# A change to a kernel

A Trainium2 kernel in raw Bass. Each change is traced through the code before it is run; then its result is given, and at the end why.

## The inputs

From the reference program:

~~~python
D_MODEL = 1024
BATCH = 1
SEQ = 512
DEPTH = 2
N_A_LAYERS = DEPTH // 2
N_B_LAYERS = DEPTH - N_A_LAYERS
GLA_HEADS = 4
GLA_DK = D_MODEL // 2 // GLA_HEADS
GLA_DV = D_MODEL // GLA_HEADS
GLA_GATE_RANK = 16
GLA_GATE_NORM = 16.0
GLA_CHUNK = 64
FOX_HEADS = 16
FOX_DH = D_MODEL // FOX_HEADS
FOX_BLOCK = 128
N_EXPERTS = 16
N_GROUPS = 4
EXPERTS_PER_GROUP = N_EXPERTS // N_GROUPS
TOP_K = 2
D_EXPERT = D_MODEL // 2
ALPHA = float((2 * DEPTH) ** 0.25)
BETA = float((8 * DEPTH) ** -0.25)
LN_EPS = 1e-5
RMS_EPS = 1e-6
kernel_name = "yoco_gla_fox_grouped_moe_deepnorm"
_drawn_inputs = setup_inputs
def setup_inputs(seed: int = 0) -> dict:
    key = jax.random.key(seed)
    ks = jax.random.split(key, 24)
    def nrm(k, shape, scale):
        return jax.random.normal(k, shape, jnp.float32) * scale
    HK = GLA_HEADS * GLA_DK
    HV = GLA_HEADS * GLA_DV
    FD = FOX_HEADS * FOX_DH
    s_in = D_MODEL ** -0.5
    x = nrm(ks[0], (BATCH, SEQ, D_MODEL), 1.0)
    gla_w_in = jnp.concatenate([
        nrm(ks[1], (N_A_LAYERS, D_MODEL, 2 * HK), s_in),
        nrm(ks[2], (N_A_LAYERS, D_MODEL, HV), s_in * BETA),
        nrm(ks[3], (N_A_LAYERS, D_MODEL, HV + GLA_GATE_RANK), s_in),
    ], axis=-1)
    gla_w_gk = nrm(ks[4], (N_A_LAYERS, GLA_GATE_RANK, HK), GLA_GATE_RANK ** -0.5)
    gla_b_gk = nrm(ks[5], (N_A_LAYERS, HK), 0.1)
    gla_norm_g = 1.0 + nrm(ks[6], (N_A_LAYERS, GLA_DV), 0.02)
    gla_w_out = nrm(ks[7], (N_A_LAYERS, HV, D_MODEL), (HV ** -0.5) * BETA)
    kv_w = jnp.concatenate([
        nrm(ks[8], (D_MODEL, FD), s_in),
        nrm(ks[9], (D_MODEL, FD), s_in * BETA),
        nrm(ks[10], (D_MODEL, FOX_HEADS), s_in),
    ], axis=-1)
    forget_bias = jax.random.uniform(ks[11], (FOX_HEADS,), jnp.float32, minval=1.0, maxval=4.0)
    fox_w_qg = nrm(ks[12], (N_B_LAYERS, D_MODEL, 2 * FD), s_in)
    fox_w_out = nrm(ks[13], (N_B_LAYERS, FD, D_MODEL), (FD ** -0.5) * BETA)
    router_w = nrm(ks[14], (D_MODEL, N_EXPERTS), s_in)
    router_bias = nrm(ks[15], (N_EXPERTS,), 0.01)
    moe_w_gate = nrm(ks[16], (DEPTH, N_EXPERTS, D_MODEL, D_EXPERT), s_in)
    moe_w_up = nrm(ks[17], (DEPTH, N_EXPERTS, D_MODEL, D_EXPERT), s_in)
    moe_w_down = nrm(ks[18], (DEPTH, N_EXPERTS, D_EXPERT, D_MODEL), (D_EXPERT ** -0.5) * BETA)
    ln_g = 1.0 + nrm(ks[19], (DEPTH, 2, D_MODEL), 0.02)
    ln_b = nrm(ks[20], (DEPTH, 2, D_MODEL), 0.02)
    return {"x": x, "gla_w_in": gla_w_in, "gla_w_gk": gla_w_gk, "gla_b_gk": gla_b_gk,
            "gla_norm_g": gla_norm_g, "gla_w_out": gla_w_out, "kv_w": kv_w,
            "forget_bias": forget_bias, "fox_w_qg": fox_w_qg, "fox_w_out": fox_w_out,
            "router_w": router_w, "router_bias": router_bias, "moe_w_gate": moe_w_gate,
            "moe_w_up": moe_w_up, "moe_w_down": moe_w_down, "ln_g": ln_g, "ln_b": ln_b}
def setup_inputs(seed=0):
    import zlib
    import numpy as np
    out = dict(_drawn_inputs(seed))
    spreads = {}
    factors = {'gla_norm_g': 2.938}
    for name, (base, spread) in spreads.items():
        noise = np.random.default_rng([zlib.crc32(name.encode()), seed]).standard_normal(out[name].shape)
        drawn = base * np.exp(spread * noise) if base else spread * noise
        out[name] = __import__('jax').numpy.asarray(drawn.astype(out[name].dtype))
    for name, factor in factors.items():
        out[name] = (out[name] * factor).astype(out[name].dtype)
    return out
~~~

## The kernel

This version passes the check below. Parts that the changes do not touch are left out, as marked.

~~~python
from contextlib import ExitStack
import concourse.bass as bass
from concourse import mybir
F32 = mybir.dt.float32
F32R = mybir.dt.float32r
BF16 = mybir.dt.bfloat16
I32 = mybir.dt.int32
U32 = mybir.dt.uint32
ALU = mybir.AluOpType
ACT = mybir.ActivationFunctionType
AX = mybir.AxisListType
P = 128
BANK = 512
class Steps:
    def __init__(self, sem):
        self.sem, self.n = sem, 0
    def mark(self, ins):
        self.n += 1
        ins.then_inc(self.sem, 1)
    def settle(self, eng):
        eng.wait_ge(self.sem, self.n)
def yoco_trunk(nc, x, gla_w_in, gla_w_gk, gla_b_gk, gla_norm_g, gla_w_out, kv_w, forget_bias, fox_w_qg,
               fox_w_out, router_w, router_bias, moe_w_gate, moe_w_up, moe_w_down, ln_g, ln_b, out):
    _, S, D = x.shape
    DEPTH, E, _, DE = moe_w_gate.shape
# ... lines 26 to 30 left out
    H_B = forget_bias.shape[0]
    DH = fox_w_out.shape[1] // H_B
# ... lines 33 to 35 left out
    T = S // P
    TABLES = 6
    K = D // P
    KE = DE // P
    CPT = P // CH
    ALPHA = float((2 * DEPTH) ** 0.25)
# ... lines 42 to 80 left out
        L, p = (0, n) if n < fox0 else (1, n - fox0)
        return L, p, 2 * p % PAIRED, (2 * p + 1) % PAIRED
    def released_for(n, high):
        L, p, lo_slot, hi_slot = mix_piece(n)
# ... lines 85 to 88 left out
    with ctx:
        def sb(name, shape, dt=F32):
            return ctx.enter_context(nc.sbuf_tensor(name, shape, dt))
        def sem(name):
            return ctx.enter_context(nc.semaphore(name))
# ... lines 94 to 96 left out
        H = sb("resid", [P, T, D])
# ... lines 98 to 107 left out
        one = sb("one", [P, 1])
        causal = sb("causal", [P, P])
        slot1 = sb("slot1", [P, P])
        rw = sb("rw", [P, K, 2, E], F32R)
# ... lines 112 to 121 left out
        ln_mv = sb("ln_mv", [P, T, 2])
        ln_bn = sb("ln_bn", [P, T, 2, 6])
        ln_r = sb("ln_r", [P, T, 3])
        half = sb("half", [P, T * H_A])
        tokv = sb("tokv", [P, TABLES, 2], U32)
        tokg = sb("tokg", [P, TABLES])
        cold_rows = sb("cold_rows", [P, 2], U32)
        cold_gate = sb("cold_gate", [P, 1])
        cold_rank = sb("cold_rank", [P, T])
# ... lines 131 to 137 stand in the diff
            for d in dims:
                n *= d
            v = arena[:, off:off + n]
            if len(dims) == 2:
                v = v.rearrange("p (a b) -> p a b", a=dims[0])
            if len(dims) == 3:
                v = v.rearrange("p (a b c) -> p a b c", a=dims[0], b=dims[1])
            return v
        ln_p = at(0, 2, D)
        q_a, k_a, gk = at(0, H_A, S), at(2048, H_A, S), at(4096, T, HK)
        mix = at(6144, T, HV)
        e_bc, k_inv, k_end = at(10240, 2, S), at(11264, 2, S), at(12288, 2, S)
        k_tok, att, states = at(13312, T, P), at(13824, T, P), at(14336, 2 * T, DV)
# ... lines 151 to 156 stand in the diff
        gate_a = at(10240, 2, BANK)
        decay_b = at(0, 2, 2, S)
        gate_b = at(2048, 2, S)
        prob = at(3072, 3, 2, S)
        prob_t = at(6144, 2, 4 * S).rearrange("p a (n q) -> p a n q", n=T)
        cumT = at(6144, S)
        kq = at(10240, 3, 2, S)
# ... lines 164 to 170 left out
        xg = at(2048, 2, D)
        Hp = at(2048, T, D)
        hid, silu = at(4096, BANK), at(4608, BANK)
        hidT, high_arena, xgT = hidT_r[:, :, :], high_r[:, :, :], xgT_r[:, :, :, :]
        yb = at(15744, 2, D)
        y_hi = nc.alloc_sbuf_tensor_at("y_hi", [P, 2, D], F32R, offset=arena_at + 4 * 15744)[:, :, :]
        y_lo = nc.alloc_sbuf_tensor_at("y_lo", [P, 2, D], F32R, offset=arena_at + 4 * 8192)[:, :, :]
        tokf, tokc, tile_base = at(18200, 2), at(18208, 2, T), at(18224, T)
        SCATTERED = E - 2
        SUM_BANKS = ((0, 1), (6, 7), (4, 5), (2, 3))
# ... lines 181 to 186 stand in the diff
        info = spare[:, 3 * BANK:3 * BANK + T * E * 4].rearrange("p (t e c) -> p t e c", t=T, c=4)
        rt = [at(14656 + 64 * n, T, E) for n in range(12)]
        rs = [at(14656 + 64 * 12 + 16 * n, T, GROUPS) for n in range(8)]
        rv = [at(14656 + 64 * 14 + 4 * n, T) for n in range(8)]
        total = at(14656 + 64 * 14 + 32, E)[0:1, :]
# ... lines 192 to 199 left out
        par_loaded, gkw_loaded = sem("par_loaded"), sem("gkw_loaded")
        consts = sem("consts")
        tp_done, tp_act, tp_dve = sem("tp_done"), sem("tp_act"), sem("tp_dve")
        proj_done = sem("proj_done")
        ev_act, ev_dve = sem("ev_act"), sem("ev_dve")
        dve_step, act_step, pool_step = sem("dve_step"), sem("act_step"), sem("pool_step")
        gr_done, gr_ev, z_done, z_min, z_abs, z_ln, gk_ready = (
            sem(n) for n in ("gr_done", "gr_ev", "z_done", "z_min", "z_abs", "z_ln", "gk_ready"))
        bc_done, bc_exp, decayed = sem("bc_done"), sem("bc_exp"), sem("decayed")
        kt_done, kt_ev, att_done, att_ev = sem("kt_done"), sem("kt_ev"), sem("att_done"), sem("att_ev")
        kv_done, st_done, o_done, o_ev, sq_done = (
            sem(n) for n in ("kv_done", "st_done", "o_done", "o_ev", "sq_done"))
        rms_in, rms_out, normed = sem("rms_in"), sem("rms_out"), sem("normed")
# ... lines 213 to 218 stand in the diff
        rt_logits, rt_in, rt_exp, rt_picked, rt_ranks, rt_ready = (
            sem(n) for n in ("rt_logits", "rt_in", "rt_exp", "rt_picked", "rt_ranks", "rt_ready"))
        rt_info, rt_total = sem("rt_info"), sem("rt_total")
        pads_clear = sem("pads_clear")
# ... lines 223 to 233 left out
        h_scaled, sums_begun = sem("h_scaled"), sem("sums_begun")
# ... lines 235 to 277 left out
        U_OUT = len(units)
        OUT_ORDER = ((0, 0), (0, 1), (1, 0), (1, 1), (0, 2), (1, 2), (0, 3), (1, 3))
        for p, t in OUT_ORDER:
            plan("ob", fox0 + 8 + p, (p, t), "dve")
        def unit_of(kind, blk):
            return next(u for u, x_ in enumerate(units) if x_[0] == kind and x_[2] == blk)
        def bank_of(u):
            if U_FOX <= u < U_PAIRS:
                return (7, 4, 5, 2, 3, 4, 5, 2)[u - U_FOX]
            return (u - U_PAIRS) % 2 if U_PAIRS <= u < U_OUT else 2 + u % 4
# ... lines 288 to 309 left out
        def taken(u):
            e = units[u][3]
            return (ev_act if e == "act" else ev_dve), sum(1 for x_ in units[:u + 1] if x_[3] == e)
# ... lines 313 to 317 left out
        TP_X, TP_MIX, TP_RT, TP_L0 = 0, [1], [2, 4], 3
# ... lines 319 to 324 left out
        def dealt(v, m):
            return v.rearrange("p (q m) -> p m q", m=m)
        def blocks(v, m):
            return v.rearrange("p (m q) -> p m q", m=m)
# ... lines 329 to 337 left out
        def _(sp):
            for t in range(T):
                sp.dma_start(H[:, t, :], x[0, t * P:(t + 1) * P, :]).then_inc(x_loaded[t], 16)
            def load(slot, src):
                dst = ring[:, slot, :].rearrange("p (k n) -> p k n", k=src.shape[1])
                sp.dma_start(dst, src).then_inc(w_loaded[slot], 16)
            def cols(w, c):
                return w[:, c * BANK:(c + 1) * BANK].rearrange("(k p) n -> p k n", p=P)
            def straight(n0, srcs):
                for m, src in enumerate(srcs):
                    n = n0 + m
                    if n == 1:
                        sp.wait_ge(par_loaded, 16 * 7)
                    if n == fox0:
                        load_sums(0)
                    if n in (fox0, fox0 + 1):
                        held = [m for m in range(HALVES) if half_slot(0, m)[0] == mix_piece(n)[2]]
                        sp.wait_ge(half_used, half_count(0, held[-1]))
# ... lines 356 to 361 stand in the diff
                    sp.wait_ge(done, 16 * (SCATTERED // 2) * (L + 1))
                for t in range(T):
                    sp.dma_start(H[:, t, :], sum_rows[t * P:(t + 1) * P, :]).then_inc(sums_loaded[t], 16)
            def experts(L):
                for n in range(HALVES):
                    kind, e = turns[n // 2]
                    h = n % 2
                    if n < 2:
                        sp.wait_ge(w_free, before_moe[L] - 2)
                    elif n < RAW_HALVES:
                        sp.wait_ge(w_free, before_moe[L])
                    else:
                        sp.wait_ge(half_used, half_count(L, n - RAW_HALVES))
# ... lines 375 to 387 left out
            for t in range(T):
                sp.wait_ge(ln_ready, 3 * T + t + 1)
                sp.dma_start(out[0][t * P:(t + 1) * P, :], H[:, t, :]).then_inc(stored, 16)
            sp.wait_ge(stored, 16 * T)
        @block.gpsimd
        def _(pool):
            own = Steps(pool_step)
# ... lines 395 to 399 left out
            def settle():
                pool.wait_ge(consts, n_const[0])
# ... lines 402 to 432 left out
            def inverse_deviation(N, t):
                pool.wait_ge(ln_stats, N * T + t + 1)
                pool.tensor_tensor(ln_r[:, t, 1:2], ln_r[:, t, 0:1], half[:, 0:1], ALU.pow).then_inc(ln_rstd, 1)
            def shift(t):
# ... lines 437 to 446 stand in the diff
            def load_ln(N):
                L, which = divmod(N, 2)
                for m, w in enumerate((ln_g, ln_b)):
                    pool.dma_start(ln_p[:, m, :], w[L, which:which + 1, :].to_broadcast([P, D])
                                   ).then_inc(lnp_loaded, 16)
            def gather(dst, rows, done):
                pool.sem_inc(moves, 1)
                pool.indirect_dma_start(out=dst, out_offset=None, in_=h_rows,
                                        in_offset=bass.IndirectOffsetOnAxis(ap=rows, axis=0),
                                        bounds_check=last_row, oob_is_err=False).then_inc(done, 16)
            def scatter(src, rows, done):
                pool.sem_inc(moves, 1)
                pool.indirect_dma_start(out=sum_rows, out_offset=bass.IndirectOffsetOnAxis(ap=rows, axis=0),
                                        in_=src, in_offset=None, bounds_check=last_row, oob_is_err=False,
                                        compute_op=ALU.add).then_inc(done, 16)
            def experts(L):
# ... lines 463 to 472 stand in the diff
                    if e == 2:
                        pool.wait_ge(xt_done, 2 * (E * L + 1))
                    gather(xg[:, e % 2, :], tokv[:, e, 0:1], gathered[e % 2])
# ... lines 476 to 514 left out
                for t in range(T):
                    if L == 0 and t < 2:
                        for q in (2 * t, 2 * t + 1):
                            pool.wait_ge(w_high, CHUNKS * fox0 + q + 1)
                            w, high, low = split_chunk(fox0, q)
                            pool.tensor_tensor(low, w, high.bitcast(F32), ALU.subtract).then_inc(w_low, 1)
# ... lines 521 to 533 left out
            pool.wait_ge(ln_ready, 2 * T)
# ... lines 535 to 549 left out
        def _(pe):
            def transpose_tile(turn, t, src):
                for kk in range(2):
                    if turn != TP_X:
                        pe.wait_ge(tp_dve, 2 * (4 * turn + t) - 1 + kk)
                    elif t == T - 1:
                        pe.wait_ge(tp_dve, 1 + kk)
                    for j in range(4):
                        mm = pe.transpose(ps[:, turn_bank(turn, t, kk), j * P:(j + 1) * P],
                                          src[:, t, (4 * kk + j) * P:(4 * kk + j + 1) * P], ident[:, :])
                    mm.then_inc(tp_done, 1)
# ... lines 561 to 566 left out
            def unit(u, frees=0, ks=range(K)):
                kind, piece, blk, _ = units[u]
                if ks[0] == 0 and bank_before(u) is not None:
                    pe.wait_ge(*taken(bank_before(u)))
                o = ps[:, bank_of(u), :]
                _, _, lo_slot, hi_slot = mix_piece(piece)
                w_hi, w_lo = (ring_r[:, slot, :].rearrange("p (k n) -> p k n", k=K)
                              for slot in (hi_slot, lo_slot))
                first = u == 0 or all(x_[1] != piece for x_ in units[:u])
                for k in ks:
                    if first and k % (K // CHUNKS) == 0:
                        pe.wait_ge(w_low, CHUNKS * piece + k // (K // CHUNKS) + 1)
                    if kind in ("qa", "ka", "qb", "kb", "gb"):
                        f = slice(blk % 4 * P, (blk % 4 + 1) * P)
                        mm = products(o, (w_hi[:, k, f], w_lo[:, k, f]), hT_block(k, slice(0, S)), k)
                    elif kind == "ob":
                        t = blk[1]
                        if u == U_OUT:
                            pe.wait_ge(o_low, k + 1)
                        left = pair_high(k)[:, t * P:(t + 1) * P], o_lo[:, t, k * P:(k + 1) * P]
                        mm = products(o, left, (w_hi[:, k, :], w_lo[:, k, :]), k)
                    else:
                        t = blk[1]
                        mm = products(o, hT_block(k, slice(t * P, (t + 1) * P)), (w_hi[:, k, :], w_lo[:, k, :]), k)
                if ks[-1] == K - 1:
                    mm.then_inc(proj_done, 1)
                    if frees:
                        if u == U_FOX + T - 1:
                            pe.wait_ge(*taken(U_FOX))
                        marker(frees)
            def marker(frees):
                pe.matmul(ps[:, 7, BANK - 2:BANK], ident[:, :], ident[:, 0:2], start=True, stop=True
                          ).then_inc(w_free, frees)
            def narrow(t, w):
                n = 2 * w.shape[3]
                for k in range(K):
                    for m, part in enumerate(hT_block(k, slice(t * P, (t + 1) * P))):
                        mm = pe.matmul(ps[:, 6, t * n:(t + 1) * n], part,
                                       w[:, k, :, :].rearrange("p a n -> p (a n)"),
                                       start=k == 0 and m == 0, stop=k == K - 1 and m == 1)
                return mm
            def tail(L):
                u0, src, _, _ = tails[L]
                for s in range(T):
                    if s == T - 1:
                        pe.wait_ge(o_ev, 4 * H_A)
                    unit(u0 + s, frees=1 if s == T - 1 else 0)
                for s in range(T + 1):
                    if s < T:
                        unit(u0 + T + s, frees=1 if s == T - 1 else 0)
# ... lines 617 to 637 stand in the diff
                    for s in range(t + 1):
                        before = upto_b if s == t else ones_b
                        pe.matmul(ps[:, 6, t * E:(t + 1) * E], before[:, :], picked_b[:, s, :],
# ... lines 641 to 645 left out
            def experts(L):
# ... lines 647 to 656 left out
                def turn_rows(src, done):
                    for kk in range(2):
# ... lines 659 to 661 left out
                        mm.then_inc(done, 1)
# ... lines 663 to 668 left out
                def wide(o, left, kind, e):
                    for h in range(2):
# ... lines 671 to 673 left out
                        for m in range(K // 2):
                            k = h * (K // 2) + m
                            rows = slice(k * P, (k + 1) * P)
                            mm = products(o, (left[:, 0, rows], left[:, 1, rows]), (high[:, m, :], low[:, m, :]), k)
                        mm.then_inc(half_used, 1)
                def down(e):
                    for h in range(2):
# ... lines 681 to 683 left out
                        for m in range(KE // 2):
                            k = h * (KE // 2) + m
                            rows = slice(k * P, (k + 1) * P)
# ... lines 687 to 797 left out
            pe.wait_ge(tp_dve, 2 * T)
# ... lines 799 to 801 left out
            for u in range(2 * H_A):
                unit(u, frees=1 if u % H_A == H_A - 1 else 0)
                if 1 <= u <= T:
                    t = u - 1
                    if t == 0:
                        pe.wait_ge(par_loaded, 16 * 7)
                        pe.wait_ge(gr_ev, 2)
                    else:
                        pe.wait_ge(z_abs, t)
# ... lines 811 to 819 left out
            def chunk_states(h, t):
                if t == 0:
                    if h == 0:
                        pe.wait_ge(*taken(U_GLA_TAIL - 2))
                        pe.wait_ge(*taken(U_GLA_TAIL - 1))
# ... lines 825 to 833 left out
                                   k_tok[c * CH:(c + 1) * CH, t, :],
                                   mix[c * CH:(c + 1) * CH, t, h * DV:(h + 1) * DV], start=True, stop=True)
                mm.then_inc(kv_done, 1)
# ... lines 837 to 842 stand in the diff
                               stop=False, skip_group_check=True)
                for c in range(CPT):
                    n = CPT * t + c
                    if n:
                        mm = pe.matmul(ps[c * CH:(c + 1) * CH, 6 + t % 2, 0:DV],
                                       q_a[:, h, n * CH:(n + 1) * CH], states[:, n, :],
                                       start=False, stop=True, skip_group_check=True)
# ... lines 850 to 855 stand in the diff
                b = h % 2
                pe.wait_ge(decayed, 3 * (h + 1))
                if h:
                    pe.wait_ge(kt_ev, h)
                else:
                    pe.wait_ge(*taken(U_GLA_TAIL - 4))
                    pe.wait_ge(*taken(U_GLA_TAIL - 3))
# ... lines 863 to 881 left out
            for s in range(T + 1):
                if s < T:
                    pe.wait_ge(ln_ready, T + s + 1)
                    transpose_tile(TP_L0, s, H)
                if s >= 1:
                    pe.wait_ge(tp_dve, 2 * (4 * TP_L0 + s))
# ... lines 888 to 901 left out
            def scores(s):
                p, i = divmod(s, T)
                if i == 0:
                    pe.wait_ge(*taken(unit_of("kb", p)))
                    pe.wait_ge(*taken(unit_of("qb", p)))
                for a in range(2):
                    if s:
                        pe.wait_ge(sc_min, 2 * (s - 1) + a + 1)
                    rows = slice(a * DH, (a + 1) * DH)
                    pe.matmul(ps[:, SCORE + a, 0:(i + 1) * P], kq[rows, p % 3, 1, i * P:(i + 1) * P],
                              kq[rows, p % 3, 0, 0:(i + 1) * P], start=True, stop=True).then_inc(sc_done, 1)
# ... lines 913 to 937 left out
            for s in (ev_act, ev_dve):
                pe.wait_ge(s, sum(1 for x_ in units[:U_PAIRS] if x_[3] == ("act" if s is ev_act else "dve")))
            for s in range(STEPS + 2):
# ... lines 941 to 943 left out
                    turn(s - 2)
                for u, h in step_halves[s]:
# ... lines 946 to 955 stand in the diff
        def _(act):
            own = Steps(act_step)
            w_in = gla_w_in[0]
            raw = [narrow_raw[:, m, :].rearrange("p (k n) -> p k n", k=K) for m in range(3)]
            act.dma_start(raw[0], w_in[:, 2 * HK + 2 * HV:].rearrange("(k p) n -> p k n", p=P)
                          ).then_inc(gkw_loaded, 16)
# ... lines 962 to 968 stand in the diff
                          ).then_inc(par_loaded, 16)
            act.dma_start(raw[2], kv_w[:, 2 * D:].rearrange("(k p) n -> p k n", p=P)).then_inc(par_loaded, 16)
            def split_narrow(m):
                if m == 0:
                    act.wait_ge(gkw_loaded, 16)
                else:
                    act.wait_ge(par_loaded, 16 * 7)
                if m == 2:
                    act.wait_ge(gr_done, 1)
                act.copy((gkf, rw, gkf)[m][:, :, 0, :], raw[m]).then_inc(par_high, 1)
# ... lines 979 to 987 left out
            def take_tile(turn, t):
                for kk in range(2):
                    act.wait_ge(tp_done, 8 * turn + 2 * t + kk + 1)
                    act.copy(hT_hi[:, 4 * kk:4 * kk + 4, t * P:(t + 1) * P],
                             ps[:, turn_bank(turn, t, kk), :].rearrange("p (k n) -> p k n", k=4)).then_inc(tp_act, 1)
            def take(u):
# ... lines 994 to 996 left out
                act.wait_ge(proj_done, u + 1)
# ... lines 998 to 1004 left out
                elif kind == "qb":
                    if blk >= 3:
                        act.wait_ge(sc_done, 8 * (blk - 2))
                    ins = act.mul(kq[:, blk % 3, 1, :], src, -float(DH) ** -0.5)
                elif kind == "gb":
                    if blk >= 2:
                        act.wait_ge(o_gated, blk - 1)
                    ins = act.activation(gate_b[:, blk % 2, :], src, ACT.Tanh, scale=0.5)
                ins.then_inc(ev_act, 1)
# ... lines 1014 to 1020 stand in the diff
                def gate_unit(m):
                    u = u0 + m
                    act.wait_ge(proj_done, u + 1)
# ... lines 1024 to 1029 left out
                for s in range(T + 1):
                    if s < T:
                        gate_unit(T + s)
                    if s >= 1:
                        take_tile(TP_MIX[L], s - 1)
# ... lines 1035 to 1038 left out
            def router(L):
                act.wait_ge(rt_in, L + 1)
                act.activation(rt[1], rt[0], ACT.Exp).then_inc(rt_exp, 1)
# ... lines 1042 to 1047 stand in the diff
                act.wait_ge(half_loaded[n % RAW_HALVES], 16 * (HALVES // RAW_HALVES * L + n // RAW_HALVES + 1))
                if n >= HIGH_HALVES:
                    act.wait_ge(half_used, half_count(L, n - HIGH_HALVES))
                elif n >= 4:
                    act.wait_ge(rt_logits, L + 1)
                elif n >= 2:
# ... lines 1054 to 1056 left out
            def experts(L):
# ... lines 1058 to 1060 left out
                def take_rows(e):
                    for kk in range(2):
                        act.wait_ge(xt_done, 2 * (E * L + e) + kk + 1)
                        act.copy(xgT[:, e % 2, 0, kk * BANK:(kk + 1) * BANK], ps[:, kk, :]).then_inc(xt_high, 1)
# ... lines 1065 to 1068 left out
                for t in range(T):
                    act.wait_ge(h_scaled, T * L + t + 1)
                    act.dma_start(sum_rows[t * P:(t + 1) * P, :], H[:, t, :]).then_inc(sums_begun, 16)
# ... lines 1072 to 1264 left out
        def _(dve):
            own = Steps(dve_step)
            def do(ins):
                own.mark(ins)
                own.settle(dve)
            def split_narrow(m):
                w = (gkf, rw, gkf)[m]
                dve.wait_ge(par_high, m + 1)
                dve.tensor_tensor(w[:, :, 1, :], narrow_raw[:, m, :].rearrange("p (k n) -> p k n", k=K),
                                  w[:, :, 0, :].bitcast(F32), ALU.subtract).then_inc(par_low, 1)
            def split(n, chunks=range(CHUNKS)):
                for q in chunks:
                    dve.wait_ge(w_high, CHUNKS * n + q + 1)
                    w, high, low = split_chunk(n, q)
                    dve.tensor_tensor(low, w, high.bitcast(F32), ALU.subtract).then_inc(w_low, 1)
            def low_half(L, n):
                dve.wait_ge(half_high, half_count(L, n))
                w, high, low = half_views(L, n)
                dve.tensor_tensor(low, w, high.bitcast(F32), ALU.subtract).then_inc(half_low, 1)
            def take_tile(turn, t):
                for kk in range(2):
                    dve.wait_ge(tp_act, 2 * (4 * turn + t) + kk + 1)
                    block = slice(4 * kk, 4 * kk + 4), slice(t * P, (t + 1) * P)
                    dve.tensor_tensor(hT_lo[:, block[0], block[1]],
                                      ps[:, turn_bank(turn, t, kk), :].rearrange("p (k n) -> p k n", k=4),
                                      hT_hi[:, block[0], block[1]].bitcast(F32), ALU.subtract).then_inc(tp_dve, 1)
            def take(u):
# ... lines 1292 to 1294 left out
                dve.wait_ge(proj_done, u + 1)
# ... lines 1296 to 1298 left out
                elif kind == "va":
                    ins = dve.tensor_copy(mix[:, blk[1], blk[0] * BANK:(blk[0] + 1) * BANK], src)
                elif kind == "vb":
                    ins = dve.tensor_copy(v_b[:, blk[1], blk[0] * BANK:(blk[0] + 1) * BANK], src)
                elif kind == "kb":
                    if blk >= 3:
# ... lines 1305 to 1314 stand in the diff
                dve.wait_ge(lnp_loaded, 32 * (N + 1))
                ins = dve.scalar_tensor_tensor(out=H[:, t, :], in0=H[:, t, :], scalar=ln_mv[:, t, 0:1],
                                               in1=ln_p[:, 0, :], op0=ALU.subtract, op1=ALU.mult)
                if N == 2 * DEPTH - 1:
                    ins.then_inc(ln_centred, 1)
                else:
                    do(ins)
            def scale(N, t):
                dve.wait_ge(ln_rstd, N * T + t + 1)
                if N % 2:
                    dst, src, shift = H[:, t, :], H[:, t, :], ln_p[:, 1, :]
                else:
                    dst, src, shift = (blocks(Hp[:, t, :], K), dealt(H[:, t, :], K),
                                       dealt(ln_p[:, 1, :], K))
                dve.scalar_tensor_tensor(out=dst, in0=src, scalar=ln_r[:, t, 1:2], in1=shift,
                                         op0=ALU.mult, op1=ALU.add).then_inc(ln_ready, 1)
            def tail(L):
                u0, src, gate, _ = tails[L]
                out_piece = units[u0 + 8][1]
                def gate_heads(m):
                    p, t = units[u0 + m][2]
                    dve.wait_ge(*taken(u0 + m))
                    v = src[:, t, p * BANK:(p + 1) * BANK]
                    dve.tensor_tensor(v, v, gate[:, m % 2, :], ALU.mult).then_inc(gated, 1)
# ... lines 1339 to 1341 left out
                for s in range(T + 1):
                    if s < T:
                        gate_heads(T + s)
# ... lines 1345 to 1368 stand in the diff
                def each_t(v, n):
                    return v.unsqueeze(1).to_broadcast([P, T, n])
# ... lines 1371 to 1378 stand in the diff
                do(dve.tensor_reduce(rv[1], rt[1], AX.X, ALU.add))
                do(dve.reciprocal(rv[2], rv[1]))
                scores, sel = rt[2], rt[3]
                do(dve.tensor_tensor(scores, rt[1], over_e(rv[2]), ALU.mult))
                do(dve.tensor_tensor(sel, scores, each_t(rbias[:, :], E), ALU.add))
# ... lines 1384 to 1411 left out
                dve.tensor_tensor(picked_b[:, :, :], rt[5], rt[7], ALU.add).then_inc(rt_picked, 1)
# ... lines 1413 to 1446 left out
            def experts(L):
# ... lines 1448 to 1535 left out
                with dve.If(most > P):
                    with dve.Fori(0, E) as e:
                        n_rows = dve.value_load(counts[0:1, bass.ds(e, 1)], min_val=0, max_val=S)
                        with dve.If(n_rows > P):
# ... lines 1540 to 1542 left out
                            with dve.Fori(0, 3) as m:
# ... lines 1544 to 1566 left out
                                dve.tensor_copy(cyb[:, BANK:2 * BANK], ps[:, 5, :]).then_inc(c_yd, 1)
# ... lines 1568 to 1575 left out
                N = 2 * L + 1
                def add_sums(t):
                    dve.wait_ge(sums_loaded[t], 16 * (L + 1))
                    dve.wait_ge(summed, T * L + t + 1)
                    for p in range(2):
                        hp = H[:, t, p * BANK:(p + 1) * BANK]
# ... lines 1582 to 1602 left out
            def take_logits(t):
                dve.wait_ge(z_done, t + 1)
                dve.tensor_scalar(gk[:, t, :], ps[:, 6, :], 0.0, None, ALU.min).then_inc(z_min, 1)
# ... lines 1606 to 1625 left out
            for t in range(T):
                dve.wait_ge(z_ln, t + 1)
                dve.tensor_tensor(gk[:, t, :], gk[:, t, :], z_t[:, t, :], ALU.subtract).then_inc(gk_ready, 1)
# ... lines 1629 to 1635 stand in the diff
                dve.scalar_tensor_tensor(out=q_a[:, h, :], in0=q_a[:, h, :], scalar=float(DK) ** -0.5,
                                         in1=e_bc[:, b, :], op0=ALU.mult, op1=ALU.mult).then_inc(decayed, 1)
                for v in (k_inv, k_end):
                    dve.tensor_tensor(v[:, b, :], v[:, b, :], k_a[:, h, :], ALU.mult).then_inc(decayed, 1)
            dve.wait_ge(*taken(H_A - 1))
            dve.wait_ge(*taken(2 * H_A - 1))
            dve.wait_ge(consts, 17)
            dve.wait_ge(par_loaded, 16 * 7)
            decay(0)
            take(U_GLA_TAIL - 2)
            for h in range(H_A):
# ... lines 1647 to 1652 left out
                for n in range(2 * T - 1):
# ... lines 1654 to 1659 left out
                    else:
                        dve.wait_ge(st_done, 7 * h + n)
                        last = n * CH + CH - 1
                        dve.scalar_tensor_tensor(out=states[:, n + 1, :], in0=states[:, n, :],
                                                 scalar=e_bc[:, b, last:last + 1], in1=kv,
                                                 op0=ALU.mult, op1=ALU.add).then_inc(st_done, 1)
# ... lines 1666 to 1669 left out
            dve.tensor_scalar(ssq, ssq, 1.0 / DV, RMS_EPS, ALU.mult, ALU.add).then_inc(rms_in, 1)
# ... lines 1671 to 1684 left out
            halves = ps[:, 6, 0:2 * T * H_B].rearrange("p (t a h) -> p t a h", t=T, a=2)
# ... lines 1686 to 1689 left out
            dve.tensor_tensor(f_log, f_log, f_tmp, ALU.subtract).then_inc(f_ready, 1)
# ... lines 1691 to 1694 left out
            def part_low(p):
                dve.wait_ge(o_high, p + 1)
                dve.tensor_tensor(pair_tokens(o_lo, p), pair_tokens(v_b, p),
                                  pair_high(p).bitcast(F32).rearrange("p (t n) -> p t n", t=T),
                                  ALU.subtract).then_inc(o_low, 1)
            def gate_pair(p):
                dve.wait_ge(*taken(unit_of("gb", p)))
                dve.wait_ge(pv_ev, p + 1)
                v = pair_tokens(v_b, p)
                dve.scalar_tensor_tensor(out=v, in0=gate_b[:, p % 2, :].rearrange("p (t n) -> p t n", t=T), scalar=1.0,
                                         in1=v, op0=ALU.add, op1=ALU.mult).then_inc(o_gated, 1)
            take(U_PAIRS)
            take(U_PAIRS + 1)
            for s in range(STEPS + 3):
                for u in ended[s - 1] if s else ():
                    take(u)
                if s < STEPS:
                    p, i = divmod(s, T)
                    w = (i + 1) * P
                    for a in range(2):
                        dve.wait_ge(sc_done, 2 * s + a + 1)
                        diag = ps[:, SCORE + a, i * P:(i + 1) * P]
                        dve.tensor_tensor(diag, diag, causal[:, :], ALU.subtract).then_inc(sc_masked, 1)
# ... lines 1718 to 1727 left out
                if 1 <= s <= STEPS:
# ... lines 1729 to 1732 left out
                    for a in range(2):
                        v = prob[:, r % 3, a, 0:w]
                        dve.tensor_scalar(v, v, rinv[:, 2 * r + a:2 * r + a + 1], None, ALU.mult).then_inc(p_norm, 1)
# ... lines 1736 to 1742 left out
            for p in range(HEADS_P):
                if gate_step[p] >= STEPS + 3:
                    gate_pair(p)
# ... lines 1746 to 1768 stand in the diff
    T = ranks.shape[1]
    for s in range(T):
        ins = dve.tensor_scalar(dst[:, s * P:(s + 1) * P], slot1[:, :], ranks[:, s, e:e + 1], None, ALU.is_equal)
    ins.then_inc(done, 1)
_INS = ["x", "gla_w_in", "gla_w_gk", "gla_b_gk", "gla_norm_g", "gla_w_out", "kv_w", "forget_bias", "fox_w_qg",
        "fox_w_out", "router_w", "router_bias", "moe_w_gate", "moe_w_up", "moe_w_down", "ln_g", "ln_b"]
_OUTS = [((1, 512, 1024), "float32")]
def kernel(**inputs):
# ... lines 1777 to 1782 left out
    for name in _INS:
        a = _np.ascontiguousarray(inputs[name])
        arrays[f"in_{name}_dram"] = a
        args.append(nc.dram_tensor(f"in_{name}_dram", a.shape, _mybir.dt.from_np(a.dtype), kind="ExternalInput").ap())
    for i, (shape, dtype) in enumerate(_OUTS):
        dt = _mybir.dt.from_np(_np.dtype(dtype))
        args.append(nc.dram_tensor(f"out_{i}_dram", shape, dt, kind="ExternalOutput").ap())
# ... lines 1790 to 1792 left out
~~~

## The check

Each version is built for the chip and then run in the instruction-level simulator with its race detector on. The run must end, and the outputs must be finite and agree with the reference within bounds. A version can fail by a data race, a semaphore race, a deadlock, NaN or inf, wrong values, a read of memory that it has not written, or a refusal by the build. The simulator fills memory that was never written with NaN and refuses most reads of bytes that still belong to an earlier tile. The race detector takes semaphore waits and drains, with what follows from them, as order. Queue order serves between TensorE's matmuls and transposes, except in the row-tile case below; on another engine it does not order a compute instruction's write after an earlier compute instruction's read, whatever the distance. It also counts as data races, when nothing orders them, two engines on one PSUM bank and 32-partition quadrant, reads included; two matmuls from different row tiles of one tiling mode into one bank and quadrant; and two Pool instructions in which different Q7 cores both read or both write the same 16 partitions, the cores being counted from each operand's start partition. A wait on an engine's compute instruction covers its earlier compute instructions. Most reads of SBUF or PSUM bytes last written under another tensor's name are refused, padding included.

## Change 1, to the kernel above

~~~diff
--- before.py
+++ after.py
@@ -131,7 +131,7 @@
         upto_b = sb("upto_b", [P, P], BF16)
         ones_b = sb("ones_b", [P, P], BF16)
         picked_b = sb("picked_b", [P, T, E], BF16)
-        ranks = sb("ranks", [P, T, E])
+        shift_logits = sb("shift_logits", [P, DEPTH, E])
         ps = ctx.enter_context(nc.psum_tensor("ps", [P, 8, BANK], F32))
         def at(off, *dims):
             n = 1
@@ -151,6 +151,9 @@
         gr_in, wgk = at(16384, S)[0:RANK + 1, :], at(16896, HK)[0:RANK + 1, :]
         normg = at(17536, DV)
         narrow_raw = at(10240, 3, K * E)
+        shift_w = at(10240 + 3 * K * E, K, E)
+        shift_col = at(10240 + 4 * K * E, DEPTH, K)
+        shift_prod = at(10240 + 5 * K * E, K, DEPTH, E)
         ssq = at(17792, T * H_A)
         rms = at(17808, T * H_A)
         squares = at(17824, DV)
@@ -181,6 +184,7 @@
         cxg, chid, csilu, chidT = at(2048, D), at(4096, BANK), at(4608, BANK), at(5120, BANK)
         cxgT, cyb = at(6144, D), at(7168, D)
         dummy = at(18000, P)
+        ranks = at(17792, T, E)
         spare = hT_hi[:, :, :].rearrange("p k s -> p (k s)")
         onehot = spare[:, 0:2 * BANK].rearrange("p (a n) -> p a n", a=2)
         coneh = spare[:, 2 * BANK:3 * BANK]
@@ -213,6 +217,9 @@
         gated = sem("gated")
         lnp_loaded = sem("lnp_loaded")
         ln_stats, ln_rstd, ln_ready = sem("ln_stats"), sem("ln_rstd"), sem("ln_ready")
+        shift_loaded, shift_in, shift_done, shift_ready = (
+            sem("shift_" + n) for n in ("loaded", "in", "done", "ready"))
+        rows_centred, row_scaled = sem("rows_centred"), sem("row_scaled")
         ln_centred, ln_scaled = sem("ln_centred"), sem("ln_scaled")
         h_stored = sem("h_stored")
         counted = sem("counted")
@@ -356,6 +363,11 @@
                     if released_for(n, False):
                         sp.wait_ge(w_free, released_for(n, False))
                     load(mix_piece(n)[2], src)
+                    if n == 3:
+                        sp.dma_start(shift_w, router_w.rearrange("(q k) n -> q k n", q=P)).then_inc(shift_loaded, 16)
+                        for L in range(DEPTH):
+                            sp.dma_start(shift_col[:, L, :], ln_b[L, 0:1, :].rearrange("a (q k) -> q (a k)", q=P)
+                                         ).then_inc(shift_loaded, 16)
             def load_sums(L):
                 sp.wait_ge(cold_end, L + 1)
                 for done in scattered:
@@ -437,10 +449,20 @@
                 pool.wait_ge(lnp_loaded, 64 * DEPTH)
                 pool.wait_ge(ln_scaled, t + 1)
                 pool.tensor_tensor(H[:, t, :], H[:, t, :], ln_p[:, 1, :], ALU.add).then_inc(ln_ready, 1)
+            def clear_pads(L):
+                pool.wait_ge(h_stored, 64 * L + 48)
+                pool.wait_ge(h_scaled, T * L + 2)
+                for n in range(2):
+                    pool.memset(xg[:, n, :], 0.0).then_inc(pads_clear, 1)
             def layer_norm_rows(N):
                 for s in range(T + 1):
                     if s < T:
                         inverse_deviation(N, s)
+                    if s == T:
+                        clear_pads(N // 2)
+                        pool.wait_ge(row_scaled, N // 2 + 1)
+                        rows = blocks(Hp[:, T - 1, :], K)
+                        pool.tensor_tensor(rows, rows, dealt(ln_p[:, 1, :], K), ALU.add).then_inc(ln_ready, 1)
                     if s >= 1:
                         pool.wait_ge(ln_ready, N * T + s)
                         pool.dma_start(h_rows[(s - 1) * P:s * P, :], Hp[:, s - 1, :]).then_inc(h_stored, 16)
@@ -463,10 +485,6 @@
                 if L == 0:
                     pool.dma_start(dummy[0:1, :], x[0, 0:1, 0:P]).then_inc(c_sca, 16)
                 pool.wait_ge(h_stored, 64 * (L + 1))
-                pool.wait_ge(h_scaled, T * L + 2)
-                pool.wait_ge(tp_done, 8 * TP_RT[L] + 4)
-                for n in range(2):
-                    pool.memset(xg[:, n, :], 0.0).then_inc(pads_clear, 1)
                 pool.wait_ge(pads_clear, 2 * (L + 1))
                 for e in range(3):
                     pool.wait_ge(tbl_ev, 2 * (E * L + e + 1))
@@ -617,21 +635,24 @@
                     if s >= 1:
                         pe.wait_ge(gated, 8 * L + T + s)
                         transpose_tile(TP_MIX[L], s - 1, src)
-                for s in range(T + 2):
-                    if s < T:
-                        pe.wait_ge(tp_dve, 2 * (4 * TP_MIX[L] + s + 1))
-                        unit(u0 + 8 + 2 * s)
-                        unit(u0 + 9 + 2 * s, frees=2 if s == T - 1 else 0)
-                    logits(L, s)
-            def logits(L, s):
-                if s >= 2:
-                    pe.wait_ge(tp_dve, 2 * (4 * TP_RT[L] + s - 1))
-                    mm = narrow(s - 2, rw)
-                    if s == T + 1:
-                        mm.then_inc(rt_logits, 1)
-                if 1 <= s <= T:
-                    pe.wait_ge(ln_ready, 2 * L * T + s)
-                    transpose_tile(TP_RT[L], s - 1, Hp)
+                for t in range(T):
+                    pe.wait_ge(tp_dve, 2 * (4 * TP_MIX[L] + t + 1))
+                    unit(u0 + 8 + 2 * t)
+                    if t >= 1:
+                        turn_centred(L, t - 1)
+                    unit(u0 + 9 + 2 * t, frees=2 if t == T - 1 else 0)
+                    if t >= 1:
+                        logits(L, t - 1)
+                turn_centred(L, T - 1)
+                logits(L, T - 1)
+            def turn_centred(L, t):
+                pe.wait_ge(rows_centred, T * L + t + 1)
+                transpose_tile(TP_RT[L], t, H)
+            def logits(L, t):
+                pe.wait_ge(tp_dve, 2 * (4 * TP_RT[L] + t + 1))
+                mm = narrow(t, rw)
+                if t == T - 1:
+                    mm.then_inc(rt_logits, 1)
             def router(L):
                 pe.wait_ge(rt_picked, L + 1)
                 for t in range(T):
@@ -837,6 +858,8 @@
             def head_output(h, t):
                 if 4 * h + t >= 2:
                     pe.wait_ge(o_ev, 4 * h + t - 1)
+                elif t == 0:
+                    pe.wait_ge(shift_ready, 1)
                 pe.wait_ge(att_ev, h + 1)
                 pe.wait_ge(st_done, 7 * h + 2 * t + 1)
                 mm = pe.matmul(ps[:, 6 + t % 2, 0:DV], att[:, t, :], mix[:, t, h * DV:(h + 1) * DV], start=True,
@@ -850,6 +873,14 @@
                 mm.then_inc(o_done, 1)
             for u in range(2 * H_A, U_GLA_TAIL):
                 if u == U_GLA_TAIL - 2:
+                    pe.wait_ge(shift_in, 2)
+                    pe.wait_ge(z_min, T)
+                    pe.wait_ge(z_abs, T)
+                    for k in range(K):
+                        mm = pe.matmul(ps[:, 6, 0:DEPTH * E], one[:, :].to_broadcast([P, P]),
+                                       shift_prod[:, k, :, :].rearrange("p a e -> p (a e)"),
+                                       start=k == 0, stop=k == K - 1)
+                    mm.then_inc(shift_done, 1)
                     decay_sums(0)
                 unit(u, frees=1 if u % T == T - 1 else 0)
             for h in range(H_A):
@@ -946,10 +977,14 @@
                     unit(u, frees=1 if h and ends_piece(u) else 0, ks=range(4 * h, 4 * h + 4))
                 if s in value_step:
                     values(value_step.index(s))
-            for s in range(T + 2):
-                for u in ((0, 1, 2), (3, 4), (5, 6), (7,), (), ())[s]:
-                    unit(U_OUT + u, frees=2 if u == 7 else 0)
-                logits(1, s)
+            for m in range(8):
+                unit(U_OUT + m, frees=2 if m == 7 else 0)
+                if m in (3, 4, 6):
+                    turn_centred(1, (3, 4, 6).index(m))
+                if m in (5, 6, 7):
+                    logits(1, m - 5)
+            turn_centred(1, T - 1)
+            logits(1, T - 1)
             router(1)
             experts(1)
         @block.scalar
@@ -962,7 +997,7 @@
             act.dma_start(wgk[0:RANK, :], gla_w_gk[0]).then_inc(par_loaded, 16)
             act.dma_start(wgk[RANK:RANK + 1, :], gla_b_gk).then_inc(par_loaded, 16)
             act.dma_start(normg, gla_norm_g.to_broadcast([P, DV])).then_inc(par_loaded, 16)
-            act.dma_start(raw[1], router_w.rearrange("(q k) n -> q k n", q=P)).then_inc(par_loaded, 16)
+            act.dma_start(raw[1], router_w.rearrange("(k p) n -> p k n", p=P)).then_inc(par_loaded, 16)
             act.dma_start(rbias[:, :], router_bias.rearrange("(a e) -> a e", a=1).to_broadcast([P, E])
                           ).then_inc(par_loaded, 16)
             act.dma_start(fbias[:, :], forget_bias.rearrange("(a e) -> a e", a=1).to_broadcast([P, H_B])
@@ -1014,7 +1049,14 @@
             def take_normed(L):
                 for t in range(T):
                     take_tile(TP_RT[L], t)
-                    act.mul(dealt(H[:, t, :], K), blocks(Hp[:, t, :], K), ALPHA).then_inc(h_scaled, 1)
+                    if t < T - 1:
+                        scale_residual(L, t)
+                act.wait_ge(ln_rstd, 2 * L * T + T)
+                act.mul(blocks(Hp[:, T - 1, :], K), dealt(H[:, T - 1, :], K), ln_r[:, T - 1, 1:2]
+                        ).then_inc(row_scaled, 1)
+            def scale_residual(L, t):
+                act.wait_ge(ln_ready, 2 * L * T + t + 1)
+                act.mul(dealt(H[:, t, :], K), blocks(Hp[:, t, :], K), ALPHA).then_inc(h_scaled, 1)
             def tail(L):
                 u0, _, gate, func = tails[L]
                 out_piece = units[u0 + 8][1]
@@ -1042,6 +1084,7 @@
                 for m in range(2):
                     act.copy(info[:, :, 0:E, m], row_id[:, :].unsqueeze(2).to_broadcast([P, T, E])
                              ).then_inc(rt_info, 1)
+                scale_residual(L, T - 1)
                 act.wait_ge(rt_ranks, L + 1)
                 act.copy(total[:, :], ps[0:1, 5, 0:E]).then_inc(rt_total, 1)
             def high_half(L, n):
@@ -1305,10 +1348,39 @@
                         dve.wait_ge(sc_done, 8 * (blk - 2))
                     ins = dve.tensor_copy(kq[:, blk % 3, 0, :], src)
                 ins.then_inc(ev_dve, 1)
+            def rows_normed(L, order):
+                N = 2 * L
+                done = []
+                for u, p, t in order:
+                    dve.wait_ge(proj_done, u + 1)
+                    hp = H[:, t, p * BANK:(p + 1) * BANK]
+                    dve.scalar_tensor_tensor(out=hp, in0=hp, scalar=ALPHA, in1=ps[:, bank_of(u), :],
+                                             op0=ALU.mult, op1=ALU.add).then_inc(ev_dve, 1)
+                    dve.wait_ge(*taken(u))
+                    own.mark(dve.bn_stats(ln_bn[:, t, p, :], hp))
+                    if done:
+                        s = done.pop(0)
+                        take_tile(TP_RT[L], s)
+                        if s < 2:
+                            low_half(L, s)
+                    if p == 1:
+                        own.settle(dve)
+                        spread(t)
+                        dve.wait_ge(lnp_loaded, 32 * (N + 1))
+                        dve.scalar_tensor_tensor(out=H[:, t, :], in0=H[:, t, :], scalar=ln_mv[:, t, 0:1],
+                                                 in1=ln_p[:, 0, :], op0=ALU.subtract, op1=ALU.mult
+                                                 ).then_inc(rows_centred, 1)
+                        if t < T - 1:
+                            dve.wait_ge(rows_centred, T * L + t + 1)
+                            scale(N, t)
+                        done.append(t)
+                take_tile(TP_RT[L], T - 1)
             def statistics(N, t):
                 for p in range(2):
                     own.mark(dve.bn_stats(ln_bn[:, t, p, :], H[:, t, p * BANK:(p + 1) * BANK]))
                 own.settle(dve)
+                spread(t)
+            def spread(t):
                 do(dve.bn_aggr(ln_mv[:, t, :], ln_bn[:, t, :, :].rearrange("p a b -> p (a b)")))
                 dve.tensor_scalar(ln_r[:, t, 0:1], ln_mv[:, t, 1:2], LN_EPS, None, ALU.add).then_inc(ln_stats, 1)
             def centre(N, t):
@@ -1345,24 +1417,7 @@
                     if s >= 1:
                         take_tile(TP_MIX[L], s - 1)
                 split(out_piece + 1)
-                def add(t):
-                    for p in range(2):
-                        u = u0 + 8 + 2 * t + p
-                        dve.wait_ge(proj_done, u + 1)
-                        hp = H[:, t, p * BANK:(p + 1) * BANK]
-                        dve.scalar_tensor_tensor(out=hp, in0=hp, scalar=ALPHA, in1=ps[:, 2 + u % 4, :],
-                                                 op0=ALU.mult, op1=ALU.add).then_inc(ev_dve, 1)
-                    dve.wait_ge(*taken(u0 + 8 + 2 * t + 1))
-                for s in range(T + 1):
-                    if s < T:
-                        add(s)
-                        statistics(2 * L, s)
-                        centre(2 * L, s)
-                        scale(2 * L, s)
-                    if s >= 1:
-                        take_tile(TP_RT[L], s - 1)
-                    if 1 <= s <= 2:
-                        low_half(L, s - 1)
+                rows_normed(L, [(u0 + 8 + 2 * t + p, p, t) for t in range(T) for p in range(2)])
             def router(L):
                 def over_e(v):
                     return v.unsqueeze(2).to_broadcast([P, T, E])
@@ -1371,8 +1426,10 @@
                 halves = ps[:, 6, 0:2 * T * E].rearrange("p (t a e) -> p t a e", t=T, a=2)
                 logits = rt[11]
                 dve.wait_ge(rt_logits, L + 1)
-                do(dve.tensor_copy(logits, halves[:, :, 1, :]))
-                do(dve.tensor_tensor(logits, halves[:, :, 0, :], logits, ALU.add))
+                do(dve.tensor_reduce(logits, halves.rearrange("p t a e -> p t e a"), AX.X, ALU.add))
+                dve.wait_ge(ln_rstd, 2 * L * T + T)
+                do(dve.tensor_tensor(logits, logits, over_e(ln_r[:, :, 1]), ALU.mult))
+                do(dve.tensor_tensor(logits, logits, each_t(shift_logits[:, L, :], E), ALU.add))
                 do(dve.tensor_reduce(rv[0], logits, AX.X, ALU.max))
                 dve.tensor_tensor(rt[0], logits, over_e(rv[0]), ALU.subtract).then_inc(rt_in, 1)
                 dve.wait_ge(rt_exp, L + 1)
@@ -1629,7 +1686,15 @@
             for u in range(2 * H_A, 2 * H_A + T):
                 take(u)
             split(gla0 + 4)
+            dve.wait_ge(shift_loaded, 16 * (DEPTH + 1))
+            for L in range(DEPTH):
+                dve.tensor_tensor(shift_prod[:, :, L, :], shift_w,
+                                  shift_col[:, L, :].unsqueeze(2).to_broadcast([P, K, E]), ALU.mult
+                                  ).then_inc(shift_in, 1)
             take(U_GLA_TAIL - 4)
+            dve.wait_ge(shift_done, 1)
+            dve.tensor_copy(shift_logits[:, :, :], ps[:, 6, 0:DEPTH * E].rearrange("p (a e) -> p a e", a=DEPTH)
+                            ).then_inc(shift_ready, 1)
             def decay(h):
                 b = h % 2
                 dve.wait_ge(bc_exp, 6 * (h + 1))
@@ -1746,23 +1811,7 @@
             part_low(6)
             part_low(7)
             split(fox0 + 9)
-            for s in range(T + 1):
-                for m in ((0, 1, 2), (3, 4), (5, 6), (7,), ())[s]:
-                    p, t = OUT_ORDER[m]
-                    u = U_OUT + m
-                    dve.wait_ge(proj_done, u + 1)
-                    hp = H[:, t, p * BANK:(p + 1) * BANK]
-                    dve.scalar_tensor_tensor(out=hp, in0=hp, scalar=ALPHA, in1=ps[:, bank_of(u), :],
-                                             op0=ALU.mult, op1=ALU.add).then_inc(ev_dve, 1)
-                if s < T:
-                    dve.wait_ge(*taken(unit_of("ob", (1, s))))
-                    statistics(2, s)
-                    centre(2, s)
-                    scale(2, s)
-                if s >= 1:
-                    take_tile(TP_RT[1], s - 1)
-                if 1 <= s <= 2:
-                    low_half(1, s - 1)
+            rows_normed(1, [(U_OUT + m, p, t) for m, (p, t) in enumerate(OUT_ORDER)])
             router(1)
             experts(1)
 def one_hots4(dve, e, dst, done, ranks, slot1):
~~~

### Trace

1. Hunks in order.
- `ranks` leaves its own tensor; `shift_logits` [128,2,16] arrives.
- Arena views `shift_w`, `shift_col`, `shift_prod`; `ranks` becomes `at(17792, T, E)`.
- Six semaphores are added.
- SP: three loads at `n == 3`.
- Pool: `clear_pads` moves into `layer_norm_rows`, and Pool adds the last row tile's shift.
- PE: the router transposes `H` instead of `Hp`; the order of units, transposes and logits changes.
- PE: `head_output` waits `shift_ready`; eight shift matmuls go to bank 6; the fox tail is reordered.
- ACT: `router_w` layout, `take_normed`, `scale_residual`.
- DVE: `rows_normed`, `spread`, the router's logits, shift products and copy.

2. Algebra. With c = (h − mean)·g in `H`, the logits are rstd·(c·w) + b·w. DVE reduces `halves` over a, multiplies by `ln_r[:, :, 1]` and adds `shift_logits[:, L, :]`. `H` is not dealt, so block k partition p of the transpose is feature 128k+p; `raw[1]` is now `"(k p) n -> p k n"`, the same row. For the shift, `shift_w` and `shift_col` both use feature 8q+k, and `ln_b[L, 0:1]` is the norm N = 2L. The values agree.

3. Arena bytes. K·E = 128: `narrow_raw` 10240–10624, `shift_w` 10624–10752, `shift_col` 10752–10768, `shift_prod` 10880–11136. The printed later users of these words are `e_bc` (10240–11264) and `gate_a`. Does `e_bc` arrive while `shift_prod` is read? ACT's exponentials follow `bc_done`, whose matmuls in `decay_sums(0)` come after the shift matmuls on PE. Those waited `shift_in` 2, which covers DVE's reads of `shift_w`. `ranks` occupies 17792–17856, starting where `yb` ends (15744+2048 = 17792) and ending before `dummy` at 18000; `ssq`, `rms` and `squares` belong to the earlier GLA phase. Views in the unprinted lines 164–170 cannot be checked.

4. Loads. All three DMAs add to `shift_loaded`, and DVE waits 48, the full total, so a partial count cannot pass. They are issued after piece 3's load, which PE needs at unit 12 anyway.

5. Deadlock around the shift? U_GLA_TAIL is 16 by the 8 q/k and 8 v units. At u = 14 PE waits `shift_in` 2, `z_min` 4, `z_abs` 4. DVE issues its products after taking units 8–11 and splitting piece 4, before take(12). DVE then takes unit 12, already issued by PE, and waits `shift_done`. PE needs nothing from DVE after `shift_in` to reach that increment. No cycle.

6. Bank 6. Its z readers are DVE's min and ACT's abs, hence the two waits. After it, `head_output(0,0)` writes bank 6: `elif t == 0: pe.wait_ge(shift_ready, 1)`. Head 0, t = 1 uses bank 7. The banks of `decay_sums` are not printed; bank 6 also holds head outputs while later decays run. The `one` operand needs a constants wait on PE; PE's waits on `consts` are in omitted lines. The stationary operand of stride 0 and fp32 product are ordinary reads from SBUF, and the output of 32 columns fits one bank.

7. `rows_normed(0)`. Items are units u0+8…u0+15. At u0+9 DVE centres tile 0 (`rows_centred` 1). At u0+10 it takes tile 0; PE runs `turn_centred(0)` after unit u0+10 and before u0+11, so the transpose exists. `logits(0)` after u0+11 needs `tp_dve` from that take. Middle trip: tile 1 is centred at u0+11 and taken at u0+12, with `turn_centred(1)` after u0+12. Last: tile 3 is centred at u0+15, then `take_tile(…, T - 1)` pairs with the closing `turn_centred`.

8. Layer 1 order: tiles finish at m = 2, 3, 5, 7. PE transposes tiles 0, 1, 2 after m = 3, 4, 6; DVE takes them at m = 3, 4, 6; logits follow m = 5, 6, 7. Each PE wait is satisfied by a DVE item that depends only on already issued units. Does `low_half(1, 0)` at m = 3 starve? It needs ACT's high half 0, and `low_half(1, 1)` at m = 4 needs high half 1. `take_normed` is printed whole and contains none; the old DVE order also needed them before the last tiles, so they must come ahead of `take_normed`.

9. hT reuse. TP_RT tile t writes columns t of `hT`; in layer 0 the units that read those columns precede `turn_centred(t)` on PE, and ACT waits `tp_done`. The Trainium skill states that matmuls complete in program order on TensorE. Closed.

10. DVE in-place ordering. Each sum is waited by `taken(u)` before `bn_stats`; `own.settle(dve)` then covers both statistics reads before the centring write. `scale` waits `rows_centred`. RAW and WAR both carry semaphores, which matters because the Trainium skill says that the Vector drain does not make a same-engine read after write safe.

11. ACT overwrites `H`. For t < 3, `scale_residual` follows `take_tile` (PE finished reading) and `ln_ready` (DVE finished reading). For t = 3, ACT itself reads `H` into `Hp`, a same-engine write-after-read. The chain `row_scaled` → Pool add → `ln_ready` 2LT+4 → ACT's wait orders it. Its scale operand `ln_r` is covered by `ln_rstd` 2LT+T.

12. Pool's tail. At s = 4 the h_rows stores of tiles 0, 1, 2 have been issued, exactly 48 on `h_stored`, the fourth not yet; so `64 * L + 48` means all three landed. `h_scaled` T·L+2 means ACT has read `Hp` tiles 0 and 1, which `xg` (2048–4096) covers. The removed `tp_done` wait guarded PE's read of `Hp`; PE now reads `H`. Could Pool and ACT wait for each other? ACT reaches h_scaled 2 and `row_scaled` before it needs the fourth `ln_ready`. No.

13. Within each norm N = 2L, `ln_ready` now has two incrementers. Pool's fourth increment follows `row_scaled`, which follows ACT's wait for the third DVE increment, so no wait can be met by a different mix. `ln_p` reaches Pool through DVE's `lnp_loaded` wait, `rows_centred`, `tp_done` and `row_scaled`. The dealt and blocks views match those in `scale`.

14. The late residual read of `Hp` tile 3 (5120–6144) happens in ACT's router before `rt_ranks`, hence before the experts. `chidT` at 5120 belongs to the cold experts after that. `info` in `hT_hi` is written after `rt_in`, so after the narrow matmuls.

15. Space falls by 128 bytes per partition outside the arena. Semaphores rise by six; the total cannot be formed from the printed lines.

16. Weighing. No certain fault appears. The riskiest new access is ACT's overwrite of `H` tile 3 after its own read, closed by `act.wait_ge(ln_ready, 2 * L * T + t + 1)`. Remaining doubt lies in unprinted places: PE's order after the write of `one`, the banks of `decay_sums`, and arena neighbours. The forecast is a pass.

Verdict before the run: it passes the check (chance of passing: 77 in 100).

### Result

The version passed the check. It also gave the right result on a Trainium2 chip.

## Why change 1 passed

A near version failed with a semaphore race:

~~~text
SemaphoreRace: Pool (I-555) waits for semaphore $174 h_stored >= 32, which can be met by Pool (I-545) (incremented it to 16), Pool (I-549) (incremented it to 32) and also by Pool (I-549) (incremented it to 32), Pool (I-553) (incremented it to 48): on hardware the wait may pass after either.
~~~

From that version to this one:

~~~diff
--- before.py
+++ after.py
@@ -451,5 +451,5 @@
                 pool.tensor_tensor(H[:, t, :], H[:, t, :], ln_p[:, 1, :], ALU.add).then_inc(ln_ready, 1)
             def clear_pads(L):
-                pool.wait_ge(h_stored, 64 * L + 32)
+                pool.wait_ge(h_stored, 64 * L + 48)
                 pool.wait_ge(h_scaled, T * L + 2)
                 for n in range(2):
~~~

The risk was greatest in `clear_pads`, which moved to a point where stores to `h_rows` may still be in flight. At `s == T` Pool has issued the stores of row tiles 0, 1 and 2, each adding 16 to `h_stored`. The fourth is issued only afterwards, in the `if s >= 1` block below. The memsets of `xg` (words 2048 to 4096) overwrite tiles 0 and 1 of `Hp`, so those two stores must have finished reading.

`pool.wait_ge(h_stored, 64 * L + 48)` asks for everything issued so far, so only one set of increments can meet it. For L = 1 the base of 64 is fixed by `pool.wait_ge(h_stored, 64 * (L + 1))` in `experts`.

The near version differs in that line alone, with `64 * L + 32`. Its message names I-545, I-549 and I-553, likely the three stores: 32 can be met by the first two or by another pair that includes the third. The deciding rule, in the message and on the Trainium skill's DMA page, is that DMAs sharing one semaphore can finish out of issue order, so a count below the total issued does not say which landed, unless the increments left out are ordered after the counted ones.

ACT's reads of the same bytes are covered by `pool.wait_ge(h_scaled, T * L + 2)`.

The trace in hindsight. The forecast was right. Step 12 decided it: three stores issued, the fourth not yet, "exactly 48 on `h_stored`", so the wait takes the full total; the near version shows the failure with 32. One step is incomplete: step 3's list of printed later users leaves out `kq`, which also starts at 10240 and covers these words; it is written only when the `qb` and `kb` units are taken, well after the shift matmuls, so nothing came of it. Step 16 named ACT's overwrite of `H` tile 3 as riskiest, while the near run's fault was the count closed in step 12. Step 8 inferred the place of the high halves from the old order, since ACT's calls of `high_half` are in lines left out. Steps 3 and 6 rested on the left-out `decay_sums`, arena views and `consts` waits. The pass settles those doubts for the simulator, and the chip run gave the right result.

To carry over. When a buffer's clearing moves to a point where several DMAs on one semaphore may be in flight, count those issued by then and check that the wait asks for the whole count, even if only the earlier ones touch the buffer, unless the increments it leaves out are ordered after those it counts.
